# A change to a kernel

A Trainium2 kernel in Tile. Each change is traced through the code before it is run; then its result is given, and at the end why.

## The inputs

From the reference program:

~~~python
D_MODEL = 1024
BATCH = 1
SEQ = 1024
DEPTH = 1
D_MIX = D_MODEL
D_CONV = D_MIX // 2
CONV_GROUPS = 8
D_GLA = D_MIX - D_CONV
GLA_HEADS = 4
HEAD_V = D_GLA // GLA_HEADS
HEAD_K = HEAD_V // 2
D_GLA_K = GLA_HEADS * HEAD_K
GATE_RANK = 16
GATE_NORMALIZER = 16.0
CHUNK = 64
D_FF = 2816
CONV_WIDTH = 3
EPS = 1e-6
SPLIT_SIZES = (D_CONV, D_CONV, D_CONV,
               D_GLA_K, D_GLA_K, D_GLA, D_GLA,
               GATE_RANK, GATE_RANK)
D_IN = sum(SPLIT_SIZES)
kernel_name = "hybrid_shortconv_gla_convffn_encoder"
_drawn_inputs = setup_inputs
def setup_inputs(seed: int = 0) -> dict:
    key = jax.random.key(seed)
    ks = jax.random.split(key, 20)
    f32 = jnp.float32
    nrm = lambda k, shape, scale: jax.random.normal(k, shape, f32) * scale
    gain = lambda k, shape: 1.0 + 0.05 * jax.random.normal(k, shape, f32)
    return {
        "x": jax.random.normal(ks[0], (BATCH, SEQ, D_MODEL), f32),
        "norm_mix_pre": gain(ks[1], (DEPTH, D_MODEL)),
        "norm_mix_post": gain(ks[2], (DEPTH, D_MODEL)),
        "norm_ffn_pre": gain(ks[3], (DEPTH, D_MODEL)),
        "norm_ffn_post": gain(ks[4], (DEPTH, D_MODEL)),
        "w_in": nrm(ks[5], (DEPTH, D_MODEL, D_IN), D_MODEL ** -0.5),
        "conv_a": nrm(ks[6], (DEPTH, CONV_WIDTH, D_CONV), CONV_WIDTH ** -0.5),
        "gate_up_fwd": nrm(ks[7], (DEPTH, GATE_RANK, D_GLA_K), GATE_RANK ** -0.5),
        "gate_bias_fwd": nrm(ks[8], (DEPTH, D_GLA_K), 0.1),
        "gate_up_bwd": nrm(ks[9], (DEPTH, GATE_RANK, D_GLA_K), GATE_RANK ** -0.5),
        "gate_bias_bwd": nrm(ks[10], (DEPTH, D_GLA_K), 0.1),
        "gla_head_norm": gain(ks[11], (DEPTH, HEAD_V)),
        "w_out": nrm(ks[12], (DEPTH, D_MIX, D_MODEL), D_MIX ** -0.5),
        "w_up": nrm(ks[13], (DEPTH, D_MODEL, 2 * D_FF), D_MODEL ** -0.5),
        "conv_ffn": nrm(ks[14], (DEPTH, CONV_WIDTH, 2 * D_FF), CONV_WIDTH ** -0.5),
        "w_down": nrm(ks[15], (DEPTH, D_FF, D_MODEL), D_FF ** -0.5),
    }
def setup_inputs(seed=0):
    import zlib
    import numpy as np
    out = dict(_drawn_inputs(seed))
    spreads = {}
    factors = {'gate_bias_fwd': 4.621, 'gate_bias_bwd': 4.306}
    for name, (base, spread) in spreads.items():
        noise = np.random.default_rng([zlib.crc32(name.encode()), seed]).standard_normal(out[name].shape)
        drawn = base * np.exp(spread * noise) if base else spread * noise
        out[name] = jnp.asarray(drawn.astype(out[name].dtype))
    for name, factor in factors.items():
        out[name] = (out[name] * factor).astype(out[name].dtype)
    return out
~~~

## The kernel

This version passes the check below.

~~~python
from contextlib import ExitStack
import concourse.bass as bass
import concourse.tile as tile
from concourse import mybir
from concourse.masks import make_identity
from concourse._compat import with_exitstack
F32 = mybir.dt.float32
F32R = mybir.dt.float32r
I32 = mybir.dt.int32
AF = mybir.ActivationFunctionType
ALU = mybir.AluOpType
PSUM = bass.MemoryType.PSUM
DRAM = bass.MemoryType.DRAM
P = 128
D = 1024
L = 1024
KT = D // P
NT = L // P
HALF = 512
HEADS = 4
DK = 64
DV = 128
CH = 64
NC = L // CH
RANK = 16
FF = 2816
NFC = FF // P
EPS = 1e-6
O_GB, O_GC, O_GV, O_Q, O_K, O_V, O_GO, O_LR = 0, 512, 1024, 1536, 1792, 2048, 2560, 3072
VR = 544
VH = VR // 2
NQ = NFC // 2
@with_exitstack
def kernel_body(
    ctx: ExitStack,
    tc: tile.TileContext,
    x: bass.AP,
    norm_mix_pre: bass.AP,
    norm_mix_post: bass.AP,
    norm_ffn_pre: bass.AP,
    norm_ffn_post: bass.AP,
    w_in: bass.AP,
    conv_a: bass.AP,
    gate_up_fwd: bass.AP,
    gate_bias_fwd: bass.AP,
    gate_up_bwd: bass.AP,
    gate_bias_bwd: bass.AP,
    gla_head_norm: bass.AP,
    w_out: bass.AP,
    w_up: bass.AP,
    conv_ffn: bass.AP,
    w_down: bass.AP,
    out: bass.AP,
):
    nc = tc.nc
    x = x[0]
    out = out[0]
    w_in = w_in[0].rearrange("(k p) n -> p k n", p=P)
    w_out = w_out[0]
    w_up = w_up[0].rearrange("(k p) n -> p k n", p=P)
    w_down = w_down[0]
    cpool = ctx.enter_context(tc.tile_pool(name="cpool", bufs=1))
    actp = ctx.enter_context(tc.tile_pool(name="actp", bufs=4))
    ypool = ctx.enter_context(tc.tile_pool(name="ypool", bufs=8))
    wpool = ctx.enter_context(tc.tile_pool(name="wpool", bufs=6))
    rawp = ctx.enter_context(tc.tile_pool(name="rawp", bufs=3))
    psp = ctx.enter_context(tc.tile_pool(name="psp", bufs=4, space=PSUM))
    dramp = ctx.enter_context(tc.tile_pool(name="dramp", bufs=8, space=DRAM))
    def ps_tile(name):
        return psp.tile([P, 1024], F32, tag="ps", name=name)
    def act_tile(name):
        return actp.tile([P, KT, HALF], F32R, tag="act", name=name)
    ident = cpool.tile([P, P], F32, tag="ident", name="ident")
    make_identity(nc, ident)
    eps = cpool.tile([P, 1], F32, tag="eps", name="eps")
    nc.vector.memset(eps, EPS)
    small = ctx.enter_context(tc.tile_pool(name="small", bufs=4))
    pinned = [False]
    def keep(ins):
        return tc.keep_in_program_order(ins) if pinned[0] else ins
    def rstd_of(ss, width, rest=None):
        n = ss.shape[1]
        v = small.tile([P, n], F32, tag=f"rv{n}", name="rv")
        a = small.tile([P, n], F32, tag=f"rs{n}", name="rs")
        t = small.tile([P, n], F32, tag=f"rt{n}", name="rt")
        bias = eps[:, 0:1] if rest is None else rest
        keep(nc.scalar.activation(a, ss, AF.Ln, bias=bias, scale=1.0 / width))
        keep(nc.vector.tensor_scalar(v, ss, 1.0 / width, bias, op0=ALU.mult, op1=ALU.add))
        keep(nc.scalar.activation(a, a, AF.Exp, scale=-0.5))
        if n == 1:
            keep(nc.vector.scalar_tensor_tensor(t, a, v[:, 0:1], a, op0=ALU.mult, op1=ALU.mult))
        else:
            nc.vector.tensor_mul(t, a, a)
            nc.vector.tensor_mul(t, t, v)
        keep(nc.vector.tensor_scalar(t, t, -0.5, 1.5, op0=ALU.mult, op1=ALU.add))
        keep(nc.vector.tensor_mul(a, a, t))
        return a
    def gain_tile(pool, g, name, bufs):
        t = pool.tile([P, D], F32, tag=name, name=name, bufs=bufs)
        nc.sync.dma_start(out=t, in_=g[0:1, :].broadcast_to([P, D]))
        return t
    def split_weight(raw, shape, name, pool=None, tag="w"):
        pool = pool or wpool
        hi = pool.tile(shape, F32R, tag=tag, name=name + "h")
        lo = pool.tile(shape, F32R, tag=tag, name=name + "l")
        nc.scalar.copy(hi, raw)
        nc.vector.tensor_sub(lo, raw, hi.bitcast(F32))
        return hi, lo
    def load_cols(pieces, name):
        n = sum(w for _, _, w in pieces)
        raw = rawp.tile([P, KT, n], F32, tag="raw", name=name + "r")
        o = 0
        for src, c0, w in pieces:
            nc.sync.dma_start(out=raw[:, :, o : o + w], in_=src[:, :, c0 : c0 + w])
            o += w
        return split_weight(raw, [P, KT, n], name)
    def act_table(name):
        tc.keep_in_program_order(nc.scalar.preload_act_table_set(name))
    def feature_chunk_halves(w, act, name, apart=False):
        wh, wl = w
        ps = ps_tile(name)
        for hf in range(2):
            if apart and hf:
                ps = ps_tile(name + "b")
            o = ps[:, hf * HALF : (hf + 1) * HALF]
            xh, xl = act[hf]
            for k in range(KT):
                keep(nc.tensor.matmul(o, wh[:, k, :], xh[:, k, :], start=(k == 0), stop=False))
                keep(nc.tensor.matmul(o, wh[:, k, :], xl[:, k, :], start=False, stop=False))
                keep(nc.tensor.matmul(o, wl[:, k, :], xh[:, k, :], start=False, stop=(k == KT - 1)))
                if k == KT // 2 - 1:
                    yield
            yield ps
    between = []
    def feature_chunk(w, act, name):
        wh, wl = w
        ps = ps_tile(name)
        o = [ps[:, hf * HALF : (hf + 1) * HALF] for hf in range(2)]
        for k in range(KT):
            for a, wt in ((0, wh), (1, wh), (0, wl)):
                for hf in range(2):
                    nc.tensor.matmul(o[hf], wt[:, k, :], act[hf][a][:, k, :], start=(k == 0 and wt is wh and a == 0),
                                     stop=(k == KT - 1 and wt is wl))
            if between:
                between.pop(0)()
        return ps
    def transpose_steps(h, act, t, name, parts=1):
        hi, lo = act[t // 4]
        sl = slice((t % 4) * P, (t % 4 + 1) * P)
        pieces = []
        for i in range(parts):
            ks = slice(i * KT // parts, (i + 1) * KT // parts)
            ps = ps_tile(f"{name}_{i}")[:, 0 : D // parts].rearrange("p (k t) -> p k t", t=P)
            for k in range(ks.start, ks.stop):
                keep(nc.tensor.transpose(ps[:, k - ks.start, :], h[:, k * P : (k + 1) * P], ident))
            pieces.append((ks, ps))
        yield
        for ks, ps in pieces:
            keep(nc.scalar.copy(hi[:, ks, sl], ps))
        yield
        for ks, ps in pieces:
            keep(nc.vector.tensor_sub(lo[:, ks, sl], ps, hi[:, ks, sl].bitcast(F32)))
    def transpose_split(h, act, t, name, parts=1):
        for _ in transpose_steps(h, act, t, name, parts):
            pass
    hT = [(act_tile(f"hTh{i}"), act_tile(f"hTl{i}")) for i in range(2)]
    mix = ExitStack()
    gp = mix.enter_context(tc.tile_pool(name="gp", bufs=1))
    V = [gp.tile([P, HEADS * DV], F32, tag=f"V{t}", name=f"V{t}") for t in range(NT)]
    lrT = gp.tile([96, L], F32R, tag="lrT", name="lrT")
    NPB = 21
    prm = cpool.tile([P, P + NPB], F32, tag="prm", name="prm")
    act_table("natural_log_exp_and_others")
    with ExitStack() as n1:
        np_ = n1.enter_context(tc.tile_pool(name="np", bufs=2))
        xts = [np_.tile([P, D], F32, tag="x", name=f"x{t}", bufs=4) for t in range(NT)]
        lr96 = np_.tile([P, NT, 96], F32R, tag="lr96", name="lr96", bufs=1)
        def load_x(t):
            nc.sync.dma_start(out=xts[t], in_=x[t * P : (t + 1) * P, :])
        def load_vr(i):
            pool = rawp if i < 3 else np_
            raw = pool.tile([P, 2, VR], F32, tag="raw", name=f"vr{i}r", bufs=3 if i < 3 else 1)
            nc.sync.dma_start(out=raw[:, :, 0:512], in_=w_in[:, 2 * i : 2 * i + 2, O_V : O_V + 512])
            nc.sync.dma_start(out=raw[:, :, 512:VR], in_=w_in[:, 2 * i : 2 * i + 2, O_LR : O_LR + 32])
            return raw
        load_x(0)
        g1 = gain_tile(np_, norm_mix_pre, "g1", 1)
        vraw = [load_vr(0), load_vr(1)]
        load_x(1)
        vraw += [load_vr(2), load_vr(3)]
        load_x(2)
        load_x(3)
        hs = [None] * NT
        def vr_tiles(i):
            pool = wpool if i < 3 else np_
            return [pool.tile([P, 2, VR], F32R, tag="w", name=f"vr{i}{c}") for c in "hl"]
        vrw = [vr_tiles(i) for i in range(4)]
        def split_hi(i):
            keep(nc.scalar.copy(vrw[i][0], vraw[i]))
        def split_lo(i):
            keep(nc.vector.tensor_sub(vrw[i][1], vraw[i], vrw[i][0].bitcast(F32)))
        def norm_stats(t):
            hs[t] = h = np_.tile([P, D], F32, tag="h", name=f"h{t}")
            ss = small.tile([P, 1], F32, tag="ss", name=f"ss{t}")
            keep(nc.scalar.activation(h, xts[t], AF.Square, accum_out=ss))
            return rstd_of(ss, D)
        def norm_scale(t, rs, parts=1):
            for i in range(parts):
                r = slice(i * D // parts, (i + 1) * D // parts)
                keep(nc.vector.scalar_tensor_tensor(hs[t][:, r], xts[t][:, r], rs[:, 0:1], g1[:, r],
                                                    op0=ALU.mult, op1=ALU.mult))
        def proj_v(t, order):
            ps = ps_tile(f"pv{t}")
            th, tl = hT[t // 4]
            sl = slice((t % 4) * P, (t % 4 + 1) * P)
            for j, (k, i) in enumerate(order):
                wh, wl = vrw[k // 2]
                a, w = ((th, wh), (tl, wh), (th, wl))[i]
                for n in range(2):
                    keep(nc.tensor.matmul(ps[:, n * 512 : n * 512 + VH], a[:, k, sl],
                                          w[:, k % 2, n * VH : (n + 1) * VH],
                                          start=(j == 0), stop=(j == 3 * KT - 1)))
                yield
            nc.scalar.copy(V[t][:, 0:VH], ps[:, 0:VH])
            nc.scalar.copy(V[t][:, VH:512], ps[:, 512 : 512 + 512 - VH])
            lr = ps[:, 512 + 512 - VH : 512 + VH]
            z = lr96[:, t, :]
            nc.vector.tensor_copy(z[:, 0:32], lr)
            nc.vector.tensor_sub(z[:, 32:64], lr, z[:, 0:32].bitcast(F32))
            nc.vector.tensor_copy(z[:, 64:96], z[:, 0:32].bitcast(F32))
        def take(it, n):
            for _ in range(n):
                next(it, None)
        pinned[0] = True
        rs = norm_stats(0)
        norm_scale(0, rs, 2)
        split_hi(0)
        split_lo(0)
        transpose_split(hs[0], hT, 0, "tx0", 2)
        split_hi(1)
        split_lo(1)
        norm_scale(1, norm_stats(1))
        split_hi(2)
        order = [(0, 0), (1, 0), (0, 2), (1, 2), (2, 0), (3, 0), (0, 1), (1, 1), (2, 1), (3, 1), (2, 2), (3, 2)]
        order += [(k, i) for ks in ((4, 5), (6, 7)) for i in (0, 1) for k in ks] + [(k, 2) for k in range(4, KT)]
        pv = proj_v(0, order)
        take(pv, 16)
        ht = transpose_steps(hs[1], hT, 1, "tx1")
        take(ht, 1)
        split_hi(3)
        split_lo(2)
        take(ht, 1)
        split_lo(3)
        take(ht, 1)
        norm_scale(2, norm_stats(2))
        take(pv, 9)
        order = [(k, i) for i in (0, 2, 1) for k in range(KT)]
        for t in range(1, NT):
            pv = proj_v(t, order)
            if t == 1:
                take(pv, 12)
            if t + 2 < NT:
                norm_scale(t + 2, norm_stats(t + 2))
            if t + 1 < NT:
                transpose_split(hs[t + 1], hT, t + 1, f"tx{t + 1}")
            if t + 3 < NT:
                load_x(t + 3)
            take(pv, 25)
            if t == 2:
                pinned[0] = False
        stk = np_.tile([P, 2, P], F32, tag="stk", name="stk", bufs=1)
        cf = conv_ffn[0].rearrange("t (r p) -> (t r) p", p=P)
        nc.sync.dma_start(out=stk[:, 0, :], in_=cf[0:P, :])
        nc.sync.dma_start(out=stk[0:4, 1, :], in_=cf[P : P + 4, :])
        nc.sync.dma_start(out=stk[4:16, 1, :], in_=conv_a[0].rearrange("t (r p) -> (t r) p", p=P))
        nc.sync.dma_start(out=stk[16:17, 1, :], in_=gla_head_norm[0:1, :])
        nc.sync.dma_start(out=stk[17:21, 1, 0:DK], in_=gate_bias_fwd[0].rearrange("(h p) -> h p", p=DK))
        nc.sync.dma_start(out=stk[17:21, 1, DK:P], in_=gate_bias_bwd[0].rearrange("(h p) -> h p", p=DK))
        pp = ps_tile("pprm")
        nc.tensor.transpose(pp[:, 0:P], stk[:, 0, :], ident)
        nc.tensor.transpose(pp[:, P : P + NPB], stk[0:NPB, 1, :], ident[0:NPB, 0:NPB])
        nc.vector.tensor_copy(prm, pp[:, 0 : P + NPB])
        pt = ps_tile("plr")
        for t in range(NT):
            nc.tensor.transpose(pt[0:96, t * P : (t + 1) * P], lr96[:, t, :].bitcast(F32), ident)
        nc.vector.tensor_copy(lrT, pt[0:96, :])
    def ffn_tap(t, r):
        return prm[:, t * 44 + r : t * 44 + r + 1]
    def conv_tap(t, r):
        return prm[:, 132 + t * 4 + r : 132 + t * 4 + r + 1]
    g_head = prm[:, 144:145]
    def gate_bias(h):
        return prm[:, 145 + h : 146 + h]
    up_raw = gp.tile([32, HEADS, P], F32, tag="upraw", name="upraw")
    up96 = gp.tile([96, HEADS, P], F32R, tag="up96", name="up96")
    nc.gpsimd.memset(up_raw, 0.0)
    nc.sync.dma_start(out=up_raw[0:RANK, :, 0:DK], in_=gate_up_fwd[0].rearrange("r (h d) -> r h d", d=DK))
    nc.sync.dma_start(out=up_raw[RANK : 2 * RANK, :, DK:P], in_=gate_up_bwd[0].rearrange("r (h d) -> r h d", d=DK))
    nc.vector.tensor_copy(up96[0:32], up_raw)
    nc.vector.tensor_copy(up96[32:64], up_raw)
    nc.vector.tensor_sub(up96[64:96], up_raw, up96[0:32].bitcast(F32))
    mask = gp.tile([P, 2, CH], I32, tag="mask", name="mask")
    rst = gp.tile([P, NC, CH], F32, tag="rst", name="rst")
    rstv = rst.rearrange("p c i -> p (c i)")
    Am = gp.tile([P, 2, HALF], F32, tag="Am", name="Am")
    mtmp = Am.rearrange("p a i -> p (a i)")[:, 0 : 2 * CH].rearrange("p (a i) -> p a i", a=2)
    nc.gpsimd.memset(mtmp, 1.0)
    for hf in range(2):
        r = slice(hf * CH, (hf + 1) * CH)
        nc.gpsimd.affine_select(out=mtmp[r, 0, :], in_=mtmp[r, 0, :], pattern=[[1, CH]], base=0,
                                channel_multiplier=-1, compare_op=ALU.is_ge, fill=0.0)
        nc.gpsimd.affine_select(out=mtmp[r, 1, :], in_=mtmp[r, 1, :], pattern=[[-1, CH]], base=0,
                                channel_multiplier=1, compare_op=ALU.is_ge, fill=0.0)
    nc.vector.tensor_copy(mask, mtmp)
    nc.gpsimd.memset(rst, 1.0)
    nc.gpsimd.memset(rst[0:DK, :, 0:1], 0.0)
    nc.gpsimd.memset(rst[DK:P, :, CH - 1 : CH], 0.0)
    nc.gpsimd.memset(Am, 0.0)
    mp = mix.enter_context(tc.tile_pool(name="mp", bufs=1))
    def unit(tag, name, dt=F32, bufs=1):
        return mp.tile([P, L], dt, tag=tag, name=name, bufs=bufs)
    yT = [None] * KT
    def gla_head(h):
        w = load_cols([(w_in, O_Q + h * DK, DK), (w_in, O_K + h * DK, DK)], f"qk{h}")
        ps = feature_chunk(w, hT, f"pqk{h}")
        qd = unit("qd", f"qd{h}", bufs=2)
        kd = unit("kd", f"kd{h}")
        nc.scalar.activation(qd[0:DK], ps[0:DK], AF.Copy, scale=DK ** -0.5)
        nc.scalar.activation(qd[DK:P], ps[0:DK], AF.Copy, scale=DK ** -0.5)
        nc.vector.tensor_copy(kd[0:DK], ps[DK:P])
        nc.scalar.copy(kd[DK:P], ps[DK:P])
        yield
        pg = ps_tile(f"pg{h}")
        for hf in range(2):
            nc.tensor.matmul(pg[:, hf * HALF : (hf + 1) * HALF], up96[:, h, :], lrT[:, hf * HALF : (hf + 1) * HALF],
                             start=True, stop=True)
        m = unit("m", f"m{h}")
        cum = unit("cum", f"cum{h}")
        nc.scalar.activation(cum, pg, AF.Abs, bias=gate_bias(h))
        nc.vector.tensor_scalar(m, pg, gate_bias(h), 0.0, op0=ALU.add, op1=ALU.min)
        nc.scalar.activation(cum, cum, AF.Exp, scale=-1.0)
        nc.scalar.activation(cum, cum, AF.Ln, bias=1.0)
        nc.vector.tensor_sub(m, m, cum)
        nc.vector.tensor_tensor_scan(cum[0:DK], rstv[0:DK], m[0:DK], 0.0, op0=ALU.mult, op1=ALU.add)
        nc.vector.tensor_tensor_scan(cum[DK:P, ::-1], rstv[DK:P, ::-1], m[DK:P, ::-1], 0.0, op0=ALU.mult, op1=ALU.add)
        cl = small.tile([P, NC], F32, tag="cl", name=f"cl{h}")
        dec = small.tile([P, NC], F32, tag="dec", name=f"dec{h}")
        cumv = cum.rearrange("p (c i) -> p c i", i=CH)
        nc.vector.tensor_copy(cl[0:DK], cumv[0:DK, :, CH - 1])
        nc.vector.tensor_copy(cl[DK:P], cumv[DK:P, :, 0])
        s = 1.0 / 16.0
        nc.scalar.activation(dec, cl, AF.Exp, scale=s)
        kin = unit("kin", f"kin{h}")
        nc.scalar.activation(m, cum, AF.Exp, scale=s)
        nc.scalar.activation(kin, cum, AF.Exp, scale=-s)
        nc.vector.tensor_sub(cumv, cl.unsqueeze(2).to_broadcast([P, NC, CH]), cumv)
        nc.scalar.activation(cum, cum, AF.Exp, scale=s)
        nc.vector.tensor_mul(qd, qd, m)
        nc.vector.tensor_mul(kin, kin, kd)
        nc.vector.tensor_mul(cum, cum, kd)
        yield
        pk = ps_tile(f"pko{h}")
        for t in range(NT):
            nc.tensor.transpose(pk[:, t * P : (t + 1) * P], cum[:, t * P : (t + 1) * P], ident)
        koT = unit("koT", f"koT{h}")
        nc.scalar.copy(koT, pk)
        A = mp.tile([P, HALF], F32, tag="A", name=f"A{h}")
        S = mp.tile([P, NC, DV], F32, tag="S", name=f"S{h}")
        nc.gpsimd.memset(S[0:DK, 0, :], 0.0)
        nc.gpsimd.memset(S[DK:P, NC - 1, :], 0.0)
        tiles = {}
        def scores(i):
            if i == 0:
                tiles["sc"] = ps_tile(f"sc{h}")
            sc = tiles["sc"]
            for c in range(4 * i, 4 * i + 4):
                r = slice((c % 2) * CH, (c % 2 + 1) * CH)
                tk = slice(c * CH, (c + 1) * CH)
                for d in range(2):
                    dr = slice(d * DK, (d + 1) * DK)
                    o0 = d * HALF + (c // 2) * CH
                    nc.tensor.matmul(sc[r, o0 : o0 + CH], kin[dr, tk], qd[dr, tk], start=True, stop=True)
            if i == 3:
                for d in range(2):
                    nc.vector.copy_predicated(
                        Am[:, d, :].rearrange("p (c i) -> p c i", i=CH),
                        mask[:, d : d + 1, :].to_broadcast([P, NC // 2, CH]),
                        sc[:, d * HALF : (d + 1) * HALF].rearrange("p (c i) -> p c i", i=CH))
                nc.vector.tensor_add(A, Am[:, 0, :], Am[:, 1, :])
        def states(i):
            b = i // 2
            if i % 2 == 0:
                tiles["kv"] = ps_tile(f"kv{h}_{b}")
            kv = tiles["kv"]
            for c8 in range(4 * (i % 2), 4 * (i % 2) + 4):
                t = b * 4 + c8 // 2
                par = c8 % 2
                r = slice(par * CH, (par + 1) * CH)
                o0 = par * HALF + (c8 // 2) * DV
                nc.tensor.matmul(kv[:, o0 : o0 + DV], koT[r, t * P : (t + 1) * P], V[t][r, h * DV : (h + 1) * DV],
                                 start=True, stop=True)
            if i % 2 == 0:
                return
            kvv = kv.rearrange("p (a i d) -> p a i d", a=2, d=DV)
            for par in range(2):
                lo_c = b * 8 + par
                n = 4 if lo_c + 6 + 1 <= NC - 1 else 3
                nc.scalar.copy(S[0:DK, lo_c + 1 : lo_c + 1 + 2 * n - 1 : 2, :], kvv[0:DK, par, 0:n, :])
                i0 = 1 if lo_c == 0 else 0
                c0 = lo_c + 2 * i0
                n = 4 - i0
                nc.scalar.copy(S[DK:P, c0 - 1 : c0 - 1 + 2 * n - 1 : 2, :], kvv[DK:P, par, i0:4, :])
            if b == 1:
                scan()
        def step_f(c):
            nc.vector.scalar_tensor_tensor(S[0:DK, c + 1, :], S[0:DK, c, :], dec[0:DK, c : c + 1], S[0:DK, c + 1, :],
                                           op0=ALU.mult, op1=ALU.add)
        def step_b(c):
            nc.vector.scalar_tensor_tensor(S[DK:P, c - 1, :], S[DK:P, c, :], dec[DK:P, c : c + 1], S[DK:P, c - 1, :],
                                           op0=ALU.mult, op1=ALU.add)
        def scan():
            for c in range(1, 8):
                step_f(c)
            for i in range(8, 15):
                step_b(NC + 6 - i)
                step_f(i)
            for c in range(7, 0, -1):
                step_b(c)
        for step, i in ((scores, 0), (states, 0), (states, 1), (states, 2), (states, 3), (scores, 1), (scores, 2), (scores, 3)):
            between.append(lambda step=step, i=i: step(i))
        yield
        po = ps_tile(f"po{h}")
        for c in range(NC):
            par = c % 2
            r = slice(par * CH, (par + 1) * CH)
            t = c // 2
            o = po[r, t * DV : (t + 1) * DV]
            nc.tensor.matmul(o, qd[:, c * CH : (c + 1) * CH], S[:, c, :], start=True, stop=False)
            nc.tensor.matmul(o, A[r, t * CH : (t + 1) * CH], V[t][r, h * DV : (h + 1) * DV], start=False, stop=True)
        on = unit("sq", f"on{h}")
        ov = on.rearrange("p (t d) -> p t d", d=DV)
        nc.scalar.activation(on, po, AF.Square)
        ss = small.tile([P, NT], F32, tag="ssh", name=f"ssh{h}")
        nc.vector.reduce_sum(out=ss, in_=ov, axis=mybir.AxisListType.X)
        rs = rstd_of(ss, DV)
        nc.vector.tensor_mul(ov, po.rearrange("p (t d) -> p t d", d=DV), rs.unsqueeze(2).to_broadcast([P, NT, DV]))
        yield
        pt = ps_tile(f"pot{h}")
        for t in range(NT):
            nc.tensor.transpose(pt[:, t * P : (t + 1) * P], on[:, t * P : (t + 1) * P], ident)
        nc.vector.scalar_tensor_tensor(yT[4 + h], pt, g_head, yT[4 + h], op0=ALU.mult, op1=ALU.mult)
    def swish_gate(h):
        w = load_cols([(w_in, O_GO + h * P, P)], f"go{h}")
        ps = feature_chunk(w, hT, f"pgo{h}")
        yT[4 + h] = ypool.tile([P, L], F32, tag="y", name=f"yT{4 + h}")
        nc.scalar.activation(yT[4 + h], ps, AF.Silu)
    def conv_tile(j, last):
        w = load_cols([(w_in, O_GC + j * P, P)], f"gc{j}")
        ps = feature_chunk(w, hT, f"pgc{j}")
        c = unit("cc", f"c{j}")
        nc.scalar.copy(c, ps)
        yield
        w = load_cols([(w_in, O_GV + j * P, P)], f"gv{j}")
        ps = feature_chunk(w, hT, f"pgv{j}")
        nc.vector.tensor_mul(c, c, ps)
        u = unit("cu", f"u{j}")
        nc.scalar.activation(u, c, AF.Copy, scale=conv_tap(1, j))
        nc.vector.scalar_tensor_tensor(u[:, 1:L], c[:, 0 : L - 1], conv_tap(0, j), u[:, 1:L], op0=ALU.mult, op1=ALU.add)
        nc.vector.scalar_tensor_tensor(u[:, 0 : L - 1], c[:, 1:L], conv_tap(2, j), u[:, 0 : L - 1],
                                       op0=ALU.mult, op1=ALU.add)
        yield
        w = load_cols([(w_in, O_GB + j * P, P)], f"gb{j}")
        yT[j] = ypool.tile([P, L], F32, tag="y", name=f"yT{j}")
        if last:
            pinned[0] = True
            for i, ps in enumerate(feature_chunk_halves(w, hT, f"pgb{j}", True)):
                if i % 2:
                    r = slice(i // 2 * HALF, (i // 2 + 1) * HALF)
                    nc.vector.tensor_mul(yT[j][:, r], u[:, r], ps[:, r])
            pinned[0] = False
        else:
            nc.vector.tensor_mul(yT[j], u, feature_chunk(w, hT, f"pgb{j}"))
    def conv_steps():
        for j in range(4):
            yield from conv_tile(j, j == 3)
            yield
    fill = conv_steps()
    gla = [gla_head(h) for h in range(HEADS)]
    for h in range(HEADS):
        swish_gate(h)
    act_table("natural_log_exp_and_others")
    next(gla[0])
    next(gla[0])
    next(fill)
    next(gla[1])
    for h in range(HEADS):
        next(gla[h])
        next(fill)
        if h + 1 < HEADS:
            next(gla[h + 1])
        next(fill)
        next(gla[h])
        if h + 2 < HEADS:
            next(gla[h + 2])
        else:
            next(fill, None)
        next(gla[h], None)
    for _ in fill:
        pass
    mix.close()
    ffn = ctx.enter_context(ExitStack())
    act2 = ffn.enter_context(tc.tile_pool(name="act2", bufs=3))
    w2p = ffn.enter_context(tc.tile_pool(name="w2p", bufs=4))
    def act2_tile(name, shape=(P, KT, HALF)):
        return act2.tile(list(shape), F32R, tag="act2", name=name)
    def split(hi, lo, src):
        nc.scalar.copy(hi, src)
        nc.vector.tensor_sub(lo, src, hi.bitcast(F32))
    korder = [4, 5, 6, 7, 0, 1, 2, 3]
    wo_h = [act2_tile(f"woh{g}", (P, 4, D)) for g in range(2)]
    wo_l = act2_tile("wol0", (P, 4, D))
    wo = {}
    for i, k in enumerate(korder):
        raw = rawp.tile([P, D], F32, tag="raw", name=f"wo{k}r")
        nc.sync.dma_start(out=raw, in_=w_out[k * P : (k + 1) * P, :])
        lo = wo_l[:, i, :] if i < 4 else w2p.tile([P, D], F32R, tag="w", name=f"wol{k}")
        wo[k] = (wo_h[i // 4][:, i % 4, :], lo)
        split(*wo[k], raw)
    yS = [(act_tile(f"yh{i}"), act_tile(f"yl{i}")) for i in range(2)]
    def split_y(hf):
        for k in korder:
            split(yS[hf][0][:, k, :], yS[hf][1][:, k, :], yT[k][:, hf * HALF : (hf + 1) * HALF])
    x2d = [dramp.tile([P, D], F32, tag="x2d", name=f"x2d{t}") for t in range(NT)]
    ep = ExitStack()
    op = ep.enter_context(tc.tile_pool(name="op", bufs=2))
    gpost = gain_tile(op, norm_mix_post, "gpost", 1)
    g2 = gain_tile(op, norm_ffn_pre, "g2", 1)
    hn = [None] * NT
    def row_tile(name):
        return ypool.tile([P, D], F32, tag="y", name=name)
    def w_out_tile(t):
        xt = op.tile([P, D], F32, tag="xr", name=f"xr{t}")
        nc.sync.dma_start(out=xt, in_=x[t * P : (t + 1) * P, :])
        ps = ps_tile(f"pw{t}")
        yh, yl = yS[t // 4]
        sl = slice((t % 4) * P, (t % 4 + 1) * P)
        for i, k in enumerate(korder):
            wh, wl = wo[k]
            for q, (a, w) in enumerate(((yh, wh), (yh, wl), (yl, wh))):
                for n in range(2):
                    ins = nc.tensor.matmul(ps[:, n * HALF : (n + 1) * HALF], a[:, k, sl], w[:, n * HALF : (n + 1) * HALF],
                                           start=(i == 0 and q == 0), stop=(i == KT - 1 and q == 2))
                    if t == 0:
                        tc.keep_in_program_order(ins)
        tmp = row_tile(f"tmp{t}")
        hn[t] = tmp
        ss = small.tile([P, 1], F32, tag="ss", name=f"ssy{t}")
        nc.scalar.activation(tmp, ps, AF.Square, accum_out=ss)
        rs = rstd_of(ss, D)
        x2 = row_tile(f"x2_{t}")
        nc.vector.scalar_tensor_tensor(x2, ps, rs[:, 0:1], gpost, op0=ALU.mult, op1=ALU.mult)
        nc.vector.tensor_add(x2, x2, xt)
        nc.sync.dma_start(out=x2d[t], in_=x2)
        ss = small.tile([P, 1], F32, tag="ss", name=f"ssx{t}")
        nc.scalar.activation(tmp, x2, AF.Square, accum_out=ss)
        rs = rstd_of(ss, D)
        nc.vector.scalar_tensor_tensor(tmp, x2, rs[:, 0:1], g2, op0=ALU.mult, op1=ALU.mult)
    b1 = []
    sums = [None] * 4
    b22 = [None] * 2
    def h2_transpose(t):
        ps = ps_tile(f"tx2_{t}").rearrange("p (k t) -> p k t", t=P)
        for k in range(KT):
            nc.tensor.transpose(ps[:, k, :], hn[t][:, k * P : (k + 1) * P], ident)
        i = t % 4
        sl = slice(i * P, (i + 1) * P)
        if t == 0:
            b1.extend((act_tile("b1h"), act_tile("b1l")))
        if t < 4:
            split(b1[0][:, :, sl], b1[1][:, :, sl], ps)
            return
        if i % 2 == 0:
            b22[i // 2] = row_tile(f"b22_{i}").rearrange("p (i k t) -> p i k t", i=2, t=P)
        last = b22[i // 2][:, i % 2]
        sums[i] = row_tile(f"sums{i}").rearrange("p (k t) -> p k t", t=P)
        t3, t2 = sums[i][:, 0:4], sums[i][:, 4:8]
        nc.scalar.copy(last, ps[:, 4:8, :])
        nc.vector.tensor_sub(t3, last, ps[:, 0:4, :])
        nc.vector.tensor_add(t2, t3, b1[0][:, 0:4, sl].bitcast(F32))
        nc.vector.tensor_add(t2, t2, b1[1][:, 0:4, sl].bitcast(F32))
    split_y(0)
    w_out_tile(0)
    split_y(1)
    for t in range(1, 5):
        w_out_tile(t)
    h2_transpose(0)
    h2_transpose(1)
    w_out_tile(5)
    h2_transpose(2)
    h2_transpose(3)
    n_w = [0]
    def w_tile(name, shape):
        n_w[0] += 1
        pool = wpool if n_w[0] % 10 < 6 else w2p
        return pool.tile(shape, F32R, tag="w", name=name)
    def product(o, a, b, start):
        (ah, al), (bh, bl) = a, b
        for k in range(4):
            for q, (w, m) in enumerate(((ah, bh), (ah, bl), (al, bh))):
                nc.tensor.matmul(o, w[:, k, :], m[:, k, :], start=start and k == 0 and q == 0, stop=k == 3 and q == 2,
                                 skip_group_check=True)
    def load_chunk(r):
        raw = rawp.tile([P, KT, P], F32, tag="raw", name=f"u{r}r")
        nc.sync.dma_start(out=raw, in_=w_up[:, :, r * P : (r + 1) * P])
        return raw
    def split_gate(c, rg):
        h, l = (w_tile(f"ug{c}{x}", [P, KT, P]) for x in "hl")
        split(h, l, rg)
        return (h[:, 0:4], l[:, 0:4]), (h[:, 4:8], l[:, 4:8])
    def split_sums(c, z, name):
        h, l = (w_tile(f"us{c}{name}{x}", [P, 2, 4, P]) for x in "hl")
        split(h, l, z)
        return (h[:, 0], l[:, 0]), (h[:, 1], l[:, 1])
    def split_last(c, rv):
        w = w_tile(f"uv{c}", [P, 2, 4, P])
        split(w[:, 0], w[:, 1], rv[:, 4:8, :])
        return w[:, 0], w[:, 1]
    def weight_sums(c, rg, rv):
        s12, s34 = (sp.tile([P, 2, 4, P], F32, tag="s", name=f"us{c}{x}") for x in ("12", "34"))
        nc.gpsimd.tensor_add(s12[:, 0], rv[:, 0:4, :], rv[:, 4:8, :])
        nc.gpsimd.tensor_sub(s34[:, 0], rg[:, 0:4, :], rv[:, 0:4, :])
        nc.gpsimd.tensor_sub(s12[:, 1], s12[:, 0], rg[:, 0:4, :])
        nc.gpsimd.tensor_sub(s34[:, 1], rg[:, 4:8, :], s12[:, 1])
        return s12, s34
    pair = {}
    N_EARLY = 3
    def begin_loads(c):
        pair.setdefault(c, {}).update(rg=load_chunk(c), rv=load_chunk(NFC + c))
    def begin(c, gate_alone=False):
        if gate_alone:
            pair[c] = dict(rg=load_chunk(c))
        else:
            begin_loads(c)
        pair[c]["a11"], pair[c]["a12"] = split_gate(c, pair[c]["rg"])
    def first(c, cv=None):
        s = pair[c]
        s["ab"] = ab = ps_tile(f"pab{c}")
        s["cv"] = row_tile(f"cv{c}") if cv is None else cv
        product(ab[:, 0:HALF], s["a11"], (b1[0][:, 0:4], b1[1][:, 0:4]), True)
        nc.scalar.copy(s["cv"][:, 0:HALF], ab[:, 0:HALF])
    def second(c):
        s = pair[c]
        product(s["ab"][:, 0:HALF], s["a12"], (b1[0][:, 4:8], b1[1][:, 4:8]), False)
    begin(0)
    w_out_tile(6)
    h2_transpose(4)
    begin(1, True)
    begin(2, True)
    w_out_tile(7)
    ep.close()
    sp = ffn.enter_context(tc.tile_pool(name="sp", bufs=3))
    def early_cv(c):
        return sp.tile([P, D], F32, tag="z", bufs=2, name=f"cv{c}")
    h2_transpose(5)
    first(0)
    h2_transpose(6)
    first(1, early_cv(1))
    h2_transpose(7)
    second(0)
    first(2, early_cv(2))
    second(1)
    second(2)
    T = {}
    def block_tile(n, name):
        T[n] = act_tile(name) if n in (1, 2) else act2_tile(name)
        v = T[n].rearrange("p (a k) t -> p a k t", a=2)
        T[n] = (v[:, 0], v[:, 1])
        return T[n]
    def split_block(n, src):
        h, l = block_tile(n, f"t{n}")
        for i in range(4):
            sl = slice(i * P, (i + 1) * P)
            split(h[:, :, sl], l[:, :, sl], src(i))
    def last_block(i):
        return b22[i // 2][:, i % 2]
    def sum_1(i):
        t1, t2 = sums[i][:, 0:4], sums[i][:, 4:8]
        nc.vector.tensor_sub(t1, last_block(i), t2)
        return t1
    def sum_4(i):
        sl = slice(i * P, (i + 1) * P)
        t4 = sums[i][:, 4:8]
        nc.gpsimd.tensor_sub(t4, b1[0][:, 4:8, sl].bitcast(F32), t4)
        nc.gpsimd.tensor_add(t4, t4, b1[1][:, 4:8, sl].bitcast(F32))
        return t4
    def sum_weights(c):
        s = pair[c]
        s["s12"], s["s34"] = weight_sums(c, s["rg"], s["rv"])
    sum_weights(0)
    split_block(2, lambda i: sums[i][:, 4:8])
    pair[0]["s1"], pair[0]["s2"] = split_sums(0, pair[0]["s12"], "a")
    split_block(3, lambda i: sums[i][:, 0:4])
    pair[0]["s3"], pair[0]["s4"] = split_sums(0, pair[0]["s34"], "b")
    split_block(1, sum_1)
    split_block(4, sum_4)
    pair[0]["a22"] = split_last(0, pair[0]["rv"])
    split_block(5, last_block)
    act_d = [dramp.tile([P, 7, HALF], F32, tag="actd", name=f"actd{q}", bufs=NQ) for q in range(NQ)]
    wd_d = [dramp.tile([P, 4, HALF], F32, tag="wdd", name=f"wdd{q}", bufs=NQ) for q in range(NQ)]
    odd = {}
    cpair = [None]
    def dwconv(r, src, name):
        u = row_tile(name)
        nc.scalar.activation(u, src, AF.Copy, scale=ffn_tap(1, r))
        nc.vector.scalar_tensor_tensor(u[:, 1:L], src[:, 0 : L - 1], ffn_tap(0, r), u[:, 1:L], op0=ALU.mult, op1=ALU.add)
        nc.vector.scalar_tensor_tensor(u[:, 0 : L - 1], src[:, 1:L], ffn_tap(2, r), u[:, 0 : L - 1],
                                       op0=ALU.mult, op1=ALU.add)
        return u
    def sixth(c):
        s = pair[c]
        product(s["ab"][:, HALF:L], s["s2"], T[2], True)
        s["cg"] = row_tile(f"cg{c}")
        nc.vector.tensor_add(s["cg"][:, HALF:L], s["cv"][:, 0:HALF], s["ab"][:, HALF:L])
    def up(c):
        s = pair[c]
        n = c + 1
        t = pair.setdefault(n, {}) if n < NFC else None
        if t is not None:
            begin_loads(n)
            sum_weights(n)
        if c % 2 == 0:
            cpair[0] = ps_tile(f"pc{c}")
        pc = cpair[0][:, (c % 2) * HALF : (c % 2 + 1) * HALF]
        lo, hi = slice(0, HALF), slice(HALF, L)
        early = c < N_EARLY
        if not early:
            first(c)
        ab, cv = s["ab"], s["cv"]
        pa, pb = ab[:, 0:HALF], ab[:, HALF:L]
        if not early or c == 0:
            sixth(c)
        cg = s["cg"]
        if t is not None and "a11" not in t:
            t["a11"], t["a12"] = split_gate(n, t["rg"])
        if not early:
            second(c)
        if n < N_EARLY:
            t["s1"], t["s2"] = split_sums(n, t["s12"], "a")
            sixth(n)
        nc.scalar.copy(cg[:, lo], pa)
        product(pb, s["s3"], T[3], False)
        nc.vector.tensor_add(cv[:, hi], cv[:, lo], pb)
        if t is not None and n >= N_EARLY:
            t["s1"], t["s2"] = split_sums(n, t["s12"], "a")
        product(pc, s["s1"], T[1], True)
        nc.vector.tensor_add(cv[:, hi], cv[:, hi], pc)
        product(pb, s["a22"], T[4], False)
        nc.vector.tensor_add(cv[:, lo], cv[:, lo], pb)
        if t is not None:
            t["s3"], t["s4"] = split_sums(n, t["s34"], "b")
        product(pc, s["s4"], T[5], False)
        nc.vector.tensor_add(cg[:, hi], cg[:, hi], pc)
        if t is not None:
            t["a22"] = split_last(n, t["rv"])
        del pair[c]
        uv = dwconv(NFC + c, cv, f"uv{c}")
        ug = dwconv(c, cg, f"uu{c}")
        nc.scalar.activation(ug, ug, AF.Silu)
        nc.vector.tensor_mul(ug, ug, uv)
        q = c // 2
        if c % 2 == 0:
            odd[q] = ug
            nc.sync.dma_start(out=act_d[q][:, 0, :], in_=ug[:, lo])
            return
        a1, a2 = odd[q], ug
        nc.sync.dma_start(out=act_d[q][:, 1:3, :].rearrange("p a t -> p (a t)"), in_=a2)
        z12, z34 = (sp.tile([P, 2, HALF], F32, tag="z", bufs=2, name=f"as{q}{x}") for x in ("12", "34"))
        nc.vector.tensor_add(z12[:, 0], a1[:, hi], a2[:, hi])
        nc.vector.tensor_sub(z12[:, 1], z12[:, 0], a1[:, lo])
        nc.vector.tensor_sub(z34[:, 0], a1[:, lo], a1[:, hi])
        nc.vector.tensor_sub(z34[:, 1], a2[:, lo], z12[:, 1])
        nc.sync.dma_start(out=act_d[q][:, 3:5, :], in_=z12)
        nc.sync.dma_start(out=act_d[q][:, 5:7, :], in_=z34)
    def down_sums(q):
        w1, w2 = (rawp.tile([P, D], F32, tag="raw", name=f"wd{2 * q + i}r") for i in range(2))
        for i, w in enumerate((w1, w2)):
            nc.sync.dma_start(out=w, in_=w_down[(2 * q + i) * P : (2 * q + i + 1) * P, :])
        lo, hi = slice(0, HALF), slice(HALF, D)
        z12, z34 = (sp.tile([P, 2, HALF], F32, tag="z", bufs=2, name=f"ws{q}{x}") for x in ("12", "34"))
        nc.gpsimd.tensor_sub(z12[:, 0], w1[:, hi], w1[:, lo])
        nc.gpsimd.tensor_sub(z34[:, 0], w2[:, hi], w1[:, hi])
        nc.gpsimd.tensor_sub(z12[:, 1], w2[:, hi], z12[:, 0])
        nc.gpsimd.tensor_sub(z34[:, 1], w2[:, lo], z12[:, 1])
        nc.sync.dma_start(out=wd_d[q][:, 0:2, :], in_=z12)
        nc.sync.dma_start(out=wd_d[q][:, 2:4, :], in_=z34)
    for c in range(NFC):
        up(c)
        if c % 2:
            down_sums(c // 2)
    act_table("natural_log_exp_and_others")
    gpost2 = sp.tile([P, D], F32, tag="s", name="gpost2")
    nc.sync.dma_start(out=gpost2, in_=norm_ffn_post[0:1, :].broadcast_to([P, D]))
    which = {1: (0, None, 0, 0), 2: (1, None, 1, 0), 3: (6, None, 1, HALF), 4: (2, 3), 5: (3, 0), 6: (4, 1), 7: (5, 2)}
    n_op, n_raw = [0], [0]
    def operands(m, q, tile=None):
        n_raw[0] += 1
        if n_raw[0] % 5 < 3:
            raw = rawp.tile([P, 2, HALF], F32, tag="raw", name=f"d{m}_{q}r")
        else:
            raw = sp.tile([P, 2, HALF], F32, tag="z", bufs=2, name=f"d{m}_{q}r")
        w = which[m]
        nc.sync.dma_start(out=raw[:, 0, :], in_=act_d[q][:, w[0], :])
        if w[1] is None:
            r = (2 * q + w[2]) * P
            nc.sync.dma_start(out=raw[:, 1, :], in_=w_down[r : r + P, w[3] : w[3] + HALF])
        else:
            nc.sync.dma_start(out=raw[:, 1, :], in_=wd_d[q][:, w[1], :])
        if m == 1 and q < 4:
            h, l = (w_tile(f"d{m}_{q}{x}", [P, 2, HALF]) for x in "hl")
        else:
            if q % 2 == 0:
                n_op[0] += 1
                open_tile[0] = act2_tile(f"d{m}_{q}") if n_op[0] % 7 in (1, 3, 5) else act_tile(f"d{m}_{q}")
            b = open_tile[0][:, 4 * (q % 2) : 4 * (q % 2) + 4, :]
            h, l = b[:, 0:2], b[:, 2:4]
        split(h, l, raw)
        return h, l
    open_tile = [None]
    def passes(o, h, l, t, start, stop, r=slice(0, HALF)):
        sl = slice(t * P, (t + 1) * P)
        for i, (a, b) in enumerate(((h, h), (h, l), (l, h))):
            nc.tensor.matmul(o, a[:, 0, sl], b[:, 1, r], start=start and i == 0, stop=stop and i == 2,
                             skip_group_check=True)
    def big_product(m, banks, start):
        for q in range(NQ):
            h, l = operands(m, q)
            for t in range(4):
                passes(banks[t], h, l, t, start and q == 0, q == NQ - 1)
    def four_banks(name):
        tiles = [ps_tile(f"{name}{i}") for i in range(2)]
        return [tiles[t // 2][:, (t % 2) * HALF : (t % 2 + 1) * HALF] for t in range(4)]
    lo, hi = slice(0, HALF), slice(HALF, D)
    y = [row_tile(f"y{t}") for t in range(NT)]
    pa = four_banks("pda")
    big_product(1, pa, True)
    for t in range(4):
        nc.scalar.copy(y[4 + t][:, lo], pa[t])
    pb = four_banks("pdb")
    big_product(6, pb, True)
    for t in range(4):
        nc.vector.tensor_add(y[t][:, hi], y[4 + t][:, lo], pb[t])
    big_product(2, pa, False)
    for t in range(4):
        nc.scalar.copy(y[t][:, lo], pa[t])
    big_product(7, pb, False)
    for t in range(4):
        nc.vector.tensor_add(y[4 + t][:, hi], y[4 + t][:, lo], pb[t])
    pa = four_banks("pdc")
    big_product(5, pa, True)
    for t in range(4):
        nc.vector.tensor_add(y[4 + t][:, hi], y[4 + t][:, hi], pa[t])
    big_product(4, pb, False)
    for t in range(4):
        nc.vector.tensor_add(y[4 + t][:, lo], y[4 + t][:, lo], pb[t])
    ops3 = [operands(3, q) for q in range(NQ)]
    def out_tile(t):
        x2 = sp.tile([P, D], F32, tag="s", name=f"x2r{t}")
        nc.sync.dma_start(out=x2, in_=x2d[t])
        o = w_tile(f"o{t}", [P, D]).bitcast(F32)
        yg = w_tile(f"yg{t}", [P, D]).bitcast(F32)
        ss = small.tile([P, 3], F32, tag="ssf", name=f"ssf{t}")
        return x2, o, yg, ss
    def finish(t, x2, yg, o, rs):
        for r in (lo, hi) if t == 3 else (slice(0, D),):
            nc.vector.scalar_tensor_tensor(o[:, r], yg[:, r], rs[:, 0:1], x2[:, r], op0=ALU.mult, op1=ALU.add)
            nc.sync.dma_start(out=out[t * P : (t + 1) * P, r], in_=o[:, r])
    for t in range(4, NT):
        x2, o, yg, ss = out_tile(t)
        nc.scalar.activation(o, y[t], AF.Square, accum_out=ss[:, 0:1])
        nc.gpsimd.tensor_mul(yg, y[t], gpost2)
        finish(t, x2, yg, o, rstd_of(ss[:, 0:1], D))
    for t in range(4):
        x2, o, yg, ss = out_tile(t)
        nc.scalar.activation(o[:, lo], y[t][:, lo], AF.Square, accum_out=ss[:, 0:1])
        nc.gpsimd.tensor_mul(yg[:, lo], y[t][:, lo], gpost2[:, lo])
        rest = eps[:, 0:1]
        edges = (0, 256, HALF) if t == 3 else (0, HALF)
        n_p = len(edges) - 1
        for i, (e0, e1) in enumerate(zip(edges, edges[1:])):
            r = slice(HALF + e0, HALF + e1)
            bank, fresh = pa[t], t == 3 and i == 1
            if fresh:
                nc.vector.tensor_add(y[t][:, r], y[t][:, r], bank[:, e0:e1])
                bank = ps_tile("pdl")
            for q in range(NQ):
                passes(bank[:, e0:e1], *ops3[q], t, fresh and q == 0, q == NQ - 1, slice(e0, e1))
            nc.vector.tensor_add(y[t][:, r], y[t][:, r], bank[:, e0:e1])
            nc.scalar.activation(o[:, r], y[t][:, r], AF.Square, accum_out=ss[:, i + 1 : i + 2])
            mul = nc.vector.tensor_mul if t == 3 and i == n_p - 1 else nc.gpsimd.tensor_mul
            s1 = ss[:, i : i + 1]
            nc.vector.tensor_scalar(s1, s1, 1.0 / D, rest, op0=ALU.mult, op1=ALU.add)
            rest = s1
            mul(yg[:, r], y[t][:, r], gpost2[:, r])
        finish(t, x2, yg, o, rstd_of(ss[:, n_p : n_p + 1], D, rest))
    ffn.close()
_INS = ['x', 'norm_mix_pre', 'norm_mix_post', 'norm_ffn_pre', 'norm_ffn_post', 'w_in', 'conv_a',
        'gate_up_fwd', 'gate_bias_fwd', 'gate_up_bwd', 'gate_bias_bwd', 'gla_head_norm',
        'w_out', 'w_up', 'conv_ffn', 'w_down']
_OUTS = [((1, 1024, 1024), 'float32')]
def kernel(**inputs):
    import numpy as _np
    import concourse.bacc as _bacc
    import concourse.tile as _tile
    from concourse import mybir as _mybir
    from concourse.bass_utils import run_bass_kernel_spmd as _run
    nc = _bacc.Bacc("TRN2", target_bir_lowering=False, num_devices=1, dynamic_dma_scratch_size=1024)
    arrays, args = {}, []
    for name in _INS:
        a = _np.ascontiguousarray(inputs[name])
        arrays[f"in_{name}_dram"] = a
        args.append(nc.dram_tensor(f"in_{name}_dram", a.shape, _mybir.dt.from_np(a.dtype), kind="ExternalInput").ap())
    for i, (shape, dtype) in enumerate(_OUTS):
        dt = _mybir.dt.from_np(_np.dtype(dtype))
        args.append(nc.dram_tensor(f"out_{i}_dram", shape, dt, kind="ExternalOutput").ap())
    with _tile.TileContext(nc) as tc:
        kernel_body(tc, *args)
    r = _run(nc, [arrays], core_ids=[0])
    got = tuple(r.results[0][f"out_{i}_dram"] for i in range(len(_OUTS)))
    return got[0]
~~~

## The check

Each version is built for the chip and then run in the instruction-level simulator with its race detector on. The run must end, and the outputs must be finite and agree with the reference within bounds. A version can fail by a data race, a semaphore race, a deadlock, NaN or inf, wrong values, a read of memory that it has not written, or a refusal by the build. The simulator fills memory that was never written with NaN and refuses most reads of bytes that still belong to an earlier tile. Tile gives a tile its slot at its first write; tiles of one tag take their slots in the order in which the code first writes them, while other ready work may be reordered; a deadlock over slots is found when the kernel is built. The race detector takes semaphore waits and drains, with what follows from them, as order. Queue order serves between TensorE's matmuls and transposes, except in the row-tile case below; on another engine it does not order a compute instruction's write after an earlier compute instruction's read, whatever the distance. It also counts as data races, when nothing orders them, two engines on one PSUM bank and 32-partition quadrant, reads included; two matmuls from different row tiles of one tiling mode into one bank and quadrant; and two Pool instructions in which different Q7 cores both read or both write the same 16 partitions, the cores being counted from each operand's start partition. A wait on an engine's compute instruction covers its earlier compute instructions. Most reads of SBUF or PSUM bytes last written under another tensor's name are refused, padding included.

## Change 1, to the kernel above

~~~diff
--- before.py
+++ after.py
@@ -729,6 +729,7 @@
             begin_loads(n)
             sum_weights(n)
         if c % 2 == 0:
+            down_sums(c // 2)
             cpair[0] = ps_tile(f"pc{c}")
         pc = cpair[0][:, (c % 2) * HALF : (c % 2 + 1) * HALF]
         lo, hi = slice(0, HALF), slice(HALF, L)
@@ -774,7 +775,7 @@
             return
         a1, a2 = odd[q], ug
         nc.sync.dma_start(out=act_d[q][:, 1:3, :].rearrange("p a t -> p (a t)"), in_=a2)
-        z12, z34 = (sp.tile([P, 2, HALF], F32, tag="z", bufs=2, name=f"as{q}{x}") for x in ("12", "34"))
+        z12, z34 = (row_tile(f"as{q}{x}").rearrange("p (a t) -> p a t", a=2) for x in ("12", "34"))
         nc.vector.tensor_add(z12[:, 0], a1[:, hi], a2[:, hi])
         nc.vector.tensor_sub(z12[:, 1], z12[:, 0], a1[:, lo])
         nc.vector.tensor_sub(z34[:, 0], a1[:, lo], a1[:, hi])
@@ -795,8 +796,6 @@
         nc.sync.dma_start(out=wd_d[q][:, 2:4, :], in_=z34)
     for c in range(NFC):
         up(c)
-        if c % 2:
-            down_sums(c // 2)
     act_table("natural_log_exp_and_others")
     gpost2 = sp.tile([P, D], F32, tag="s", name="gpost2")
     nc.sync.dma_start(out=gpost2, in_=norm_ffn_post[0:1, :].broadcast_to([P, D]))
~~~

### Trace

1. Hunks in order.
- Hunk 1: `down_sums(c // 2)` is now called inside `up(c)` for even c, after `begin_loads(n)` and `sum_weights(n)`. It touches tag "raw" of `rawp` (3 slots), tag "z" of `sp` (`bufs=2`), the Pool queue and DRAM `wd_d[q]`.
- Hunk 2: `as{q}12` and `as{q}34` move from tag "z" to `row_tile`, tag "y" of `ypool` (8 slots), viewed as [P, 2, 512].
- Hunk 3: the call of `down_sums` after odd c is removed.

2. Coverage. Even c from 0 to 20 gives q from 0 to 10, and NQ = 22 // 2 = 11. Each `wd_d[q]` is written before `operands` reads it. `down_sums` is defined before the loop that calls `up`, so the name resolves.

3. Tag "z", order of first writes. `first(1, early_cv(1))` writes cv1 and `first(2, early_cv(2))` writes cv2, which takes both slots. The next "z" tile used to be `as012` at the end of `up(1)`. It is now `ws012`, written at the top of `up(0)` by `nc.gpsimd.tensor_sub(z12[:, 0], w1[:, hi], w1[:, lo])`.

4. When do the slots come free? cv1 is last read in `up(1)` by `dwconv(NFC + c, cv, ...)`. cv2 is last read in `up(2)`. So `ws012` waits for cv1's release, and `ws034` needs the other slot, held by cv2. In the passing order, `as012` waits for cv1, is stored to `act_d` and released, so one slot can cycle while cv2 stays. Does that still work here? `z12[:, 1] = w2[:, hi] - z12[:, 0]` needs only z12 and w2, so z12 can be completed and stored ahead of `z34[:, 0]` if ready work is reordered. But `z34[:, 1] = w2[:, lo] - z12[:, 1]` reads z12, so z12 is not released before z34 is written. Both tiles must be live together, which needs cv1 and cv2 both released. The same shape held in the passing code, `z34[:, 1] = a2[:, lo] - z12[:, 1]`, so the claim of one slot cycling is wrong: there too `as034` waited for cv2's release in `up(2)`. That closed there because of what step 5 counts.

5. Tag "raw", 3 slots, order of first writes around the start. Passing order: rg0, rv0, rg1, rg2 (from `begin`), then `up(0)`: rg1', rv1; `up(1)`: rg2', rv2; then wd0r, wd1r; `up(2)`: rg3, rv3. Releasing cv2 needs `product(pb, s["s3"], ...)` and `s["a22"]` of pair 2, which come from rg2' and rv2, both written ahead of wd0r. wd0r and wd1r hold two slots until `ws034` is finished, and cv2's chain needs no later raw tile. No cycle there.

6. New order: `up(0)`: rg1', rv1, wd0r, wd1r; `up(1)`: rg2', rv2; `up(2)`: rg3, rv3, wd2r, wd3r. rg1' and rv1 release after `split_last(n, t["rv"])` in `up(0)`. wd0r and wd1r then hold two slots. Their last reads are `z34[:, 0] = w2[:, hi] - w1[:, hi]` (w1 and w2) and `z34[:, 1] = w2[:, lo] - z12[:, 1]` (w2). Both write `ws034`, so both raw tiles stay until `ws034` has a slot.

7. Does the one free raw slot suffice for pair 2? rg2' takes it. `weight_sums(c, rg, rv)` reads both at once: `tensor_sub(s34[:, 0], rg[:, 0:4, :], rv[:, 0:4, :])`. rg2' cannot release before rv2 is loaded, and rv2 has no slot. Same-tag order puts wd0r and wd1r ahead of rg2' and rv2, so reordering cannot let rv2 in first.

8. The cycle. rv2 waits for a raw slot, held by wd0r, wd1r and rg2'. wd0r and wd1r wait for `ws034`. By step 4, `ws034` needs a slot while `ws012` holds cv1's, and `ws012` cannot release first because `z34[:, 1]` reads it. So `ws034` waits for cv2. cv2's last reads in `up(2)` follow `tensor_add(cv[:, lo], cv[:, lo], pb)` after `product(pb, s["a22"], T[4], False)`, and `a22` of pair 2 is `split_last(n, t["rv"])` from rv2. Each link waits on the next, on every schedule.

9. Hunk 2. The shape [P, 1024] F32 fits the "y" slot. All four halves are written before the two stores. At odd c from 3 on, after `dwconv`, the live tiles are a1, ug and the two new ones, plus uv, cv and cg on their way out, at most 7 or 8 of 8, and those release without needing newer tiles. This is tight but forms no cycle.

10. Later trips. At c = 2 to 20, cv comes from `row_tile`, and "z" holds only the `ws` pairs, which free after their stores. Middle trip c = 10 and last call c = 20 would proceed. Operands, engines and PSUM banks of `down_sums` are unchanged, and no pool grows.

11. Weighing. The slot cycle across "raw" and "z" at c = 0 to 2 is certain on every schedule and is found when the kernel is built, before any simulation. No other fault was found. The forecast is a deadlock.

Verdict before the run: it deadlocks (chance of passing: 4 in 100).

### Result

The version deadlocked.

~~~text
DeadlockException: Deadlock detected!
Tile ws012_3803 (needed by I-3805, InstTensorTensor from kernel.py::791) is waiting for a slot of tag 'z' of pool 'sp' (bufs=2); all of that tag's slots are held by cv1_3613, cv2_3654.
Tile u24r_3917 (needed by I-3918, InstDMACopy from kernel.py::614) is waiting for a slot of tag 'raw' of pool 'rawp' (bufs=3); all of that tag's slots are held by u2r_3915, wd0r_3799, wd1r_3800.
If the tiles on a line above must be live at the same time, raise bufs= for their tag or give some of them another tag.
  line 924, in kernel: with _tile.TileContext(nc) as tc:
~~~

## Why change 1 failed

Another version passed the same check. Against the failing version:

~~~diff
--- before.py
+++ after.py
@@ -728,8 +728,9 @@
         if t is not None:
             begin_loads(n)
             sum_weights(n)
+        if c >= N_EARLY and (c % 2 == 1 or c == NFC - 2):
+            down_sums(c // 2 - 1 if c % 2 else NQ - 1)
         if c % 2 == 0:
-            down_sums(c // 2)
             cpair[0] = ps_tile(f"pc{c}")
         pc = cpair[0][:, (c % 2) * HALF : (c % 2 + 1) * HALF]
         lo, hi = slice(0, HALF), slice(HALF, L)
~~~

The move puts `down_sums(0)` at the top of `up(0)`. Tag "raw" (3 slots) is now first written as u1r, u23r, wd0r, wd1r, then u2r, u24r in `up(1)`. Tile's slot rule, stated in the check, decides the case: one tag's tiles are first written in code order; here each is held until its last read.

`nc.gpsimd.tensor_sub(z12[:, 0], w1[:, hi], w1[:, lo])` needs a "z" slot for ws012, but cv1 and cv2 from `early_cv` hold both. wd0r and wd1r therefore stay unread. u2r takes the third raw slot and cannot leave, because `weight_sums` reads it together with u24r, which has no slot.

cv2 needs u24r through `split_last(n, t["rv"])`. cv1 needs it too, by the same write-order rule: its last reader writes uv1, which follows cg2 in tag "y", and `sixth(n)` writes cg2 from pair 2's sums. The message names the holders, not this link.

In the original kernel wd0r and wd1r came after u2r and u24r, so both cv tiles could finish.

The guard `c >= N_EARLY and (c % 2 == 1 or c == NFC - 2)` makes `up(3)` the first call, after the last readers of cv1 and cv2. Odd c from 3 to 21 gives q from 0 to 9, and c = 20 gives q = 10. This removes the cycle and is a cure.

On a chip. The build stops while the instructions are being ordered, so no program exists and nothing reaches a chip.

The trace in hindsight. Steps 6 and 7 decided it: their three raw holders and the blocked rv2 (u24r) match the message.

Step 8, "while `ws012` holds cv1's", is false: ws012 never gets a slot, and cv1 and cv2 still hold both. The trace missed that cv1's release also depends on u24r.

Step 6, "rg1' and rv1 release after `split_last`", is false for rg1': only `weight_sums` reads it, since "a11" is already in `t`.

Step 10, "At c = 2 to 20, cv comes from `row_tile`", is false at c = 2, where cv is `early_cv(2)` in "z".

Step 9's doubt is settled: the passing version keeps the `as` tiles in "y". The tiles listed there number 7.

To carry over. When a call that allocates tiles moves earlier, list the new first-write order of each tag it uses. For each tile still holding a slot, follow its last reader back, through the write order of other tags as well, to see whether it needs a tile now queued behind the moved ones.
